# A change to a kernel

A Trainium2 kernel in raw Bass. Each change is traced through the code before it is run; then its result is given, and at the end why.

## The inputs

From the reference program:

~~~python
D_MODEL = 1024
BATCH = 1
SEQ = 256
DEPTH = 2
CTX_LEN = 256
GRID_W = 64
N_MOD = 6
NA_HEADS = 8
NA_HEAD_DIM = 64
NA_WIDTH = NA_HEADS * NA_HEAD_DIM
WIN_R_MAX = 8
WIN_C = 16
QC_BLK = 16
KC_BLK = QC_BLK + WIN_C
DN_HEADS = 4
DN_HEAD_DIM = 128
DN_WIDTH = DN_HEADS * DN_HEAD_DIM
DN_CONV = 5
DN_CHUNK = 64
ROPE_BASE = 10000.0
SC_WIDTH = 512
SC_CONV = 3
N_BRANCH = 3
N_EXPERTS = 16
N_GROUPS = 4
EXPERTS_PER_GROUP = N_EXPERTS // N_GROUPS
TOP_K = 2
D_EXPERT = 512
EPS = 1e-6
NEG_INF = -1e30
P_SIZES = (3 * NA_WIDTH, 3 * DN_WIDTH, DN_WIDTH, 4 * DN_HEADS, 3 * SC_WIDTH, N_BRANCH * D_MODEL)
P_TOTAL = 3 * NA_WIDTH + 3 * DN_WIDTH + DN_WIDTH + 4 * DN_HEADS + 3 * SC_WIDTH + N_BRANCH * D_MODEL
kernel_name = "hybrid_natten_deltanet_shortconv_moe_dit"
_drawn_inputs = setup_inputs
def setup_inputs(seed: int = 0) -> dict:
    key = jax.random.key(seed)
    ks = jax.random.split(key, 32)
    f32 = jnp.float32
    nrm = lambda k, shape, scale: jax.random.normal(k, shape, f32) * scale
    dt = jnp.exp(jax.random.uniform(ks[14], (DEPTH, 2, DN_HEADS), f32, math.log(1e-3), math.log(1e-1)))
    return {
        'x': nrm(ks[0], (BATCH, SEQ, D_MODEL), 1.0),
        'c': nrm(ks[1], (BATCH, D_MODEL), 1.0),
        'ctx': nrm(ks[2], (BATCH, CTX_LEN, D_MODEL), 1.0),
        'c_ctx': nrm(ks[3], (D_MODEL,), 1.0),
        'w_ada': nrm(ks[4], (DEPTH, D_MODEL, N_MOD * D_MODEL), 0.5 * D_MODEL ** -0.5),
        'b_ada': nrm(ks[5], (DEPTH, N_MOD * D_MODEL), 0.02),
        'norm_mix_g': 1.0 + nrm(ks[6], (DEPTH, D_MODEL), 0.02),
        'norm_ffn_g': 1.0 + nrm(ks[7], (DEPTH, D_MODEL), 0.02),
        'w_in': nrm(ks[8], (DEPTH, D_MODEL, P_TOTAL), D_MODEL ** -0.5),
        'na_q_norm_g': 1.0 + nrm(ks[9], (DEPTH, NA_HEAD_DIM), 0.02),
        'na_k_norm_g': 1.0 + nrm(ks[10], (DEPTH, NA_HEAD_DIM), 0.02),
        'na_rpb': nrm(ks[11], (DEPTH, NA_HEADS, 2 * WIN_R_MAX - 1, 2 * WIN_C - 1), 0.1),
        'dn_conv_w': nrm(ks[12], (DEPTH, DN_CONV, 3 * DN_WIDTH), DN_CONV ** -0.5),
        'dn_a_log': jnp.log(jax.random.uniform(ks[13], (DEPTH, 2, DN_HEADS), f32, 1.0, 16.0)),
        'dn_dt_bias': dt + jnp.log(-jnp.expm1(-dt)),
        'dn_out_norm_g': 1.0 + nrm(ks[15], (DEPTH, DN_HEAD_DIM), 0.02),
        'sc_conv_w': nrm(ks[16], (DEPTH, SC_CONV, SC_WIDTH), SC_CONV ** -0.5),
        'w_branch_na': nrm(ks[17], (DEPTH, NA_WIDTH, D_MODEL), NA_WIDTH ** -0.5),
        'w_branch_dn': nrm(ks[18], (DEPTH, DN_WIDTH, D_MODEL), DN_WIDTH ** -0.5),
        'w_branch_sc': nrm(ks[19], (DEPTH, SC_WIDTH, D_MODEL), SC_WIDTH ** -0.5),
        'w_out': nrm(ks[20], (DEPTH, D_MODEL, D_MODEL), D_MODEL ** -0.5),
        'w_router': nrm(ks[21], (D_MODEL, N_EXPERTS), D_MODEL ** -0.5),
        'router_bias': nrm(ks[22], (N_EXPERTS,), 0.01),
        'moe_w_gate': nrm(ks[23], (DEPTH, N_EXPERTS, D_MODEL, D_EXPERT), D_MODEL ** -0.5),
        'moe_w_up': nrm(ks[24], (DEPTH, N_EXPERTS, D_MODEL, D_EXPERT), D_MODEL ** -0.5),
        'moe_w_down': nrm(ks[25], (DEPTH, N_EXPERTS, D_EXPERT, D_MODEL), D_EXPERT ** -0.5),
    }
def setup_inputs(seed=0):
    import zlib
    import numpy as np
    out = dict(_drawn_inputs(seed))
    spreads = {}
    factors = {'na_q_norm_g': 8.0, 'na_k_norm_g': 8.0, 'na_rpb': 32.328, 'dn_out_norm_g': 6.396}
    for name, (base, spread) in spreads.items():
        noise = np.random.default_rng([zlib.crc32(name.encode()), seed]).standard_normal(out[name].shape)
        drawn = base * np.exp(spread * noise) if base else spread * noise
        out[name] = jnp.asarray(drawn.astype(out[name].dtype))
    for name, factor in factors.items():
        out[name] = (out[name] * factor).astype(out[name].dtype)
    return out
~~~

## The kernel

This version passes the check below. Parts that the changes do not touch are left out, as marked.

~~~python
from contextlib import ExitStack
import numpy as np
# ... lines 3 to 8 stand in the diff
AX_X = mybir.AxisListType.X
P = 128
D_MODEL, SEQ, CTX_LEN, DEPTH = 1024, 256, 256, 2
GRID_W = 64
NA_HEADS, NA_D, DN_HEADS, DN_D = 8, 64, 4, 128
WIN_C, WIN_R_MAX = 16, 8
N_EXPERTS, N_GROUPS, D_EXPERT = 16, 4, 512
EPS = 1e-6
NEG_INF = -1e30
TOK = CTX_LEN + SEQ
KT = D_MODEL // P
NTT = TOK // P
RING = 6
CHUNK = 2048
NT = 54
# ... lines 24 to 34 left out
T_OT = 32
T_STATE = 44
T_WORK = ((4, 5, 6, 7, 8, 9, 10, 11), (20, 21, 22, 23, 50, 51, 52, 53))
T_MERGED = 12
T_BR, T_SG = 4, 8
T_ROWS, T_ROUTE = 10, 36
T_MODROW = 24
# ... lines 42 to 47 stand in the diff
TILES_ADA, TILES_IN, TILES_MERGE, TILES_OUT, TILES_EXP = 24, 40, 48, 8, 4
TILES_LAYER = TILES_ADA + TILES_IN + TILES_MERGE + TILES_OUT + N_EXPERTS * TILES_EXP
# ... lines 50 to 55 stand in the diff
    t = TILES_LAYER * l
    for chunks, tiles, of in ((CHUNKS_ADA, TILES_ADA, lambda m: m), (CHUNKS_IN, TILES_IN, lambda m: 2 * m + 1),
                              (CHUNKS_MERGE, TILES_MERGE, lambda m: 8 * (m // 3) + (3, 5, 7)[m % 3]),
# ... lines 59 to 104 left out
    def __init__(self, sem, names, before=0):
        self.sem, self.names, self.seen = sem, names, 0
# ... lines 107 to 110 left out
    def next(self, name):
        assert self.names[self.seen] == name, (self.names[self.seen], name)
        self.seen += 1
        return self.sem
def build(nc, x, c, ctx, c_ctx, w_ada, b_ada, norm_mix_g, norm_ffn_g, w_in, na_q_norm_g, na_k_norm_g, na_rpb,
# ... lines 116 to 122 left out
    comb_rows = nc.dram_tensor("comb_rows", [DEPTH, N_EXPERTS, TOK], F32).ap()
    with ExitStack() as stack:
        def sb(name, shape, dt=F32):
            return stack.enter_context(nc.sbuf_tensor(name, shape, dt))
        def sem(name):
# ... lines 128 to 135 stand in the diff
        col_a = [sb(f"col_a{l}", [P, RA_N]) for l in range(DEPTH)]
        col_b = [sb(f"col_b{l}", [P, RB_N]) for l in range(DEPTH)]
        wab = [sb(f"wab{l}", [P, KT, 16]) for l in range(DEPTH)]
        alog = [sb(f"alog{l}", [P, 8]) for l in range(DEPTH)]
        dtb = [sb(f"dtb{l}", [P, 8]) for l in range(DEPTH)]
        rpb = T[0:NA_HEADS * 15, T_ROWS + 1, 0:P * DEPTH].rearrange("r (l c) -> r l c", l=DEPTH)
# ... lines 142 to 147 stand in the diff
        gdec = sb("gdec", [P, 2, NTT, 4])
        tmp_g = sb("tmp_g", [P, 3, NTT, 8])
        beta = sb("beta", [P, NTT, 8])
        negG = sb("negG", [P, 2, NTT, 4])
        ea = sb("ea", [P, 8])
        zero_row = sb("zero_row", [1, P])
        glast = sb("glast", [P, 2, 4])
        mx = sb("mx", [P, 2, 4])
        rs = T[:, T_ROUTE, :].rearrange("p (i t n) -> p i t n", i=8, t=NTT)
        rcmp = T[:, T_ROUTE + 1, 0:256].rearrange("p (t g i j) -> p t g i j", t=NTT, g=N_GROUPS, i=4)
        combT = T[0:N_EXPERTS, F_COMBT, :]
        pair = T[:, T_ROUTE + 2, 0:128].rearrange("p (t n w) -> p t n w", t=NTT, n=N_EXPERTS)
        slot_comb = sb("slot_comb", [P, N_EXPERTS])
        slot_tok = sb("slot_tok", [P, N_EXPERTS], U32)
        tok_slot = sb("tok_slot", [P, 2, NTT], U32)
        flag = sb("flag", [P, 1], U32)
        bank = [stack.enter_context(nc.psum_tensor(f"bank{i}", [P, 512], F32)) for i in range(8)]
# ... lines 165 to 170 left out
        s_chunk = [sem(f"s_chunk{i}") for i in range(RING)]
        s_tile = [sem(f"s_tile{b}") for b in range(2)]
        s_taken = [sem(f"s_taken{b}") for b in range(2)]
# ... lines 174 to 179 stand in the diff
            links[name] += 1
            ins.then_inc(chain[name], 1)
            eng.wait_ge(chain[name], links[name])
        def line(name, names):
            return Line(sem(name), names)
        shared = {}
        def on(name, names):
            s_, before = shared[name] if name in shared else (sem(name), 0)
# ... lines 188 to 195 stand in the diff
            return tt >= 2 or l < DEPTH - 1
        CH = [[(j, d, (j if d == 0 else (1, 0, 3, 2)[j])) for j in range(4) for d in range(2)] for _ in range(1)][0]
# ... lines 198 to 210 left out
        for l in range(DEPTH):
            e = {}
            n = f"L{l}"
            t0 = 256 if l == DEPTH - 1 else 0
            e["t0"] = t0
# ... lines 216 to 225 stand in the diff
            e["sq"] = on("sq_act", list(range(20)))
            e["st"] = on("st_pe", list(range(20)))
            e["rt"] = on("rt_act", list(range(20)))
            e["nrm"] = on("nrm_dve", list(range(20)))
# ... lines 230 to 258 left out
            e["ra"] = line(n + "router_act", ["sig"])
            e["rd"] = on("router_dve", ["comb", "rk", "ov", "flag", "slots", "back"])
            e["oh"] = on("onehot_dve", list(range(N_EXPERTS)))
            e["ohp"] = line(n + "onehot_pe", list(range(N_EXPERTS)))
# ... lines 263 to 269 stand in the diff
            e["bt"] = line(n + "back_pe", list(range(2 * NTT)))
            e["bx"] = line(n + "back_x_dve", list(range(2 * NTT)))
            e["f_chunk"] = [sem(n + f"f_chunk{i}") for i in range(RING)]
# ... lines 273 to 278 left out
        def chunk_wait(eng, C0, i, per, s):
            assert per % RING == 0 or isinstance(i, int)
            if isinstance(i, int):
                q = C0 + per * i + s
                eng.wait_ge(s_chunk[q % RING], 16 * (q // RING + 1))
# ... lines 284 to 289 stand in the diff
        def _(sp):
            def load(C_, src, k):
                sp.dma_start(w_view(C_, k), src).then_inc(s_chunk[C_ % RING], 16)
            def room(C_):
                if C_ >= RING:
                    u = last_tile_of(C_ - RING)
                    sp.wait_ge(s_tile[u % 2], u // 2 + 1)
            for l in range(DEPTH):
# ... lines 298 to 302 left out
                with sp.Fori(1, CHUNKS_ADA // RING) as i:
                    for s in range(RING):
                        u = TILES_LAYER * l + s
                        sp.wait_ge(s_tile[u % 2], i * (RING // 2) + (u // 2 + 1 - RING // 2))
# ... lines 307 to 367 left out
        def _(pool):
# ... lines 369 to 388 left out
            pool.wait_ge(setup_dve.sem, setup_dve["rpbzero"])
            for l in range(DEPTH):
                pool.dma_start(rpb[:, l, 48:79], na_rpb[l].rearrange("h r c -> (h r) c")).then_inc(s_rpb, 16)
            pool.wait_ge(setup_dve.sem, setup_dve["rpb"])
# ... lines 393 to 395 left out
            for l in range(DEPTH):
# ... lines 397 to 423 left out
                        pool.wait_ge(dd.sem, dd[(j - 1, "S")])
# ... lines 425 to 453 left out
                for n_, tt in enumerate(range(e["t0"] // P, NTT)):
                    if n_ >= 2:
                        pool.wait_ge(e["bt"].sem, 2 * (n_ - 2) + 2)
                    for i in range(2):
                        t_ = T_GATHER + 4 * (n_ % 2) + 2 * i
# ... lines 459 to 475 left out
        def _(pe):
            mm = nc.tensor.matmul
            def tp(out_, in_):
                k = in_.shape[0]
                return nc.tensor.transpose(out_, in_, C[0:k, CA["ident"]][:, 0:k])
            def tile(U0, per, i, j, pairs):
                u = U0 + j
                b = u % 2
                if isinstance(i, int):
                    pe.wait_ge(s_taken[b], (u + per * i) // 2 + 1)
                else:
                    pe.wait_ge(s_taken[b], i * (per // 2) + (u // 2 + 1))
                n = len(pairs)
                for k, (a_, r_) in enumerate(pairs):
                    w_ = r_.shape[1]
                    last = mm(bank[b][:, TOK - w_:TOK], a_, r_, start=(k == 0), stop=(k == n - 1))
                last.then_inc(s_tile[b], 1)
            pe.wait_ge(s_const, 16)
            pe.wait_ge(s_xin, 16 * NTT)
            for k in range(KT):
                if k >= 6:
                    pe.wait_ge(setup_dve.sem, setup_dve[f"x{k - 6}"])
# ... lines 498 to 500 left out
            pe.wait_ge(s_rows, 16 * 12 * DEPTH)
            for i in range(2 * DEPTH):
                rows_, n = ((rows_a, RA_N), (rows_b, RB_N))[i % 2]
                if i >= 2:
# ... lines 505 to 511 stand in the diff
                q = CHUNKS_LAYER * l
                U = TILES_LAYER * l
# ... lines 514 to 533 stand in the diff
                        pe.wait_ge(e[w + "sq"].sem, e[w + "sq"][k])
                        last = mm(bk[:, :], cm("ones"), T[:, k, :], start=(k == 0), stop=(k == KT - 1))
                    last.then_inc(e[w + "ms"].next("ms"), 1)
                mean_square("n1", bank[3])
                pe.wait_ge(e["bias_ld"], 16 * 16)
                for i in range(6):
                    if i >= 4:
                        pe.wait_ge(e["biasm"].sem, e["biasm"][i - 4])
                    mm(bank[4 + i % 4][:, :], cm("flip"), T[:, T_BIAS + i, :], start=True, stop=True).then_inc(e["biasf"].next(i), 1)
                for k in range(KT):
                    pe.wait_ge(e["n1h"].sem, e["n1h"][k])
                with pe.Fori(0, 2) as i:
                    for s in range(6):
                        chunk_wait(pe, q, i, 6, s)
# ... lines 548 to 552 left out
                pe.wait_ge(s_small, 16 * (3 * DEPTH + 2))
# ... lines 554 to 558 left out
                def stat(n_, src, w_, cols):
                    pe.wait_ge(e["sq"].sem, e["sq"][n_])
                    if n_ >= 2:
                        pe.wait_ge(e["rt"].sem, e["rt"][n_ - 2])
                    mm(bank[4 + n_ % 2][:, cols], cm(w_), T[:, T_SQ + n_ % 2, cols], start=True, stop=True)\
                        .then_inc(e["st"].next(n_), 1)
                for s in range(8):
                    chunk_wait(pe, q, 0, 0, s)
# ... lines 567 to 648 left out
                            pe.wait_ge(dd.sem, dd[(j - 1, "S")])
# ... lines 650 to 734 left out
                pe.wait_ge(e["sc"].sem, 1)
# ... lines 736 to 763 left out
                for n_ in range(t0 // 64, 2 * NTT):
                    tt, hf = divmod(n_, 2)
# ... lines 766 to 776 left out
                for x_ in range(N_EXPERTS):
                    pe.wait_ge(e["oh"].sem, e["oh"][x_])
# ... lines 779 to 781 left out
                    last.then_inc(e["ohp"].next(x_), 1)
                pe.wait_ge(e["rd"].sem, e["rd"]["ov"])
                mm(bank[5][:, 256:257], cm("ones"), mx[:, 0, 0:1], start=True, stop=True).then_inc(e["rp"].next("flag"), 1)
                def rows_turned(i, x_, first):
                    if first:
                        pe.wait_ge(e["xg"][i], 16)
# ... lines 788 to 810 stand in the diff
                    pe.wait_ge(s_taken[1], p_ * 4 + (2 * i + U // 2 + 2))
# ... lines 812 to 824 stand in the diff
                with pe.Fori(0, N_EXPERTS // 2 - 1) as p_:
                    expert(p_, 0, False)
# ... lines 827 to 838 left out
                with pe.If(pe.value_load(flag[0:1, 0:1], min_val=0, max_val=1) > 0):
# ... lines 840 to 843 left out
                    with pe.Fori(0, N_EXPERTS) as x_:
                        for s in range(6):
                            pe.wait_ge(e["f_chunk"][s], x_ * 16 + 16)
                            if s == 4:
                                pe.wait_ge(e["f_hid"], x_ * 4 + 8)
                            for m in range(2 if s < 4 else 4):
                                j = 2 * s + m if s < 4 else 4 * s - 8 + m
                                pe.wait_ge(e["f_taken"][j % 2], x_ * 8 + (j // 2 + 1))
# ... lines 852 to 863 left out
        def _(act):
            sc = nc.scalar
            eps = C[:, CA["eps"]]
            act.wait_ge(setup_dve.sem, setup_dve["rows0"])
# ... lines 868 to 873 stand in the diff
                U = TILES_LAYER * l
                lat, full = slice(t0, TOK), slice(0, TOK)
                def taken(u, ins):
                    ins.then_inc(s_taken[u % 2], 1)
# ... lines 878 to 896 stand in the diff
                with act.Fori(0, 2) as i:
                    for j in range(12):
                        cols = lat if j < 4 else full
                        act.wait_ge(s_tile[j % 2], i * 6 + ((U + j) // 2 + 1))
                        taken(j, sc.activation(T[:, bass.ds(i * 12 + j, 1), cols].rearrange("p a b -> p (a b)"), bank[j % 2][:, cols], ACT.Copy))
                U += 24
                act.wait_ge(s_small, 16 * (3 * DEPTH + 2))
                sc.activation(ea[:], alog[l][:], ACT.Exp).then_inc(e["aba"].next("ea"), 1)
                act.wait_ge(e["abd"].sem, e["abd"]["x"])
                sc.activation(tmp_g[:, 1], tmp_g[:, 1], ACT.Exp).then_inc(e["aba"].next("e"), 1)
                act.wait_ge(e["aba"].sem, e["aba"]["e"])
                sc.activation(tmp_g[:, 1], tmp_g[:, 1], ACT.Ln, bias=1.0).then_inc(e["aba"].next("ln"), 1)
                sc.activation(beta[:], ab[:, :, 1, :], ACT.Sigmoid).then_inc(e["aba"].next("sig"), 1)
                def square(n_, src, cols):
                    if n_ >= 2:
                        act.wait_ge(e["st"].sem, e["st"][n_ - 2])
                    sc.activation(T[:, T_SQ + n_ % 2, cols], src, ACT.Square).then_inc(e["sq"].next(n_), 1)
                def root(n_, cols, n):
# ... lines 915 to 917 left out
                    sc.activation(T[:, T_RT + n_ % 2, cols], bank[4 + n_ % 2][:, cols], ACT.Sqrt, bias=eps, scale=1.0 / n)\
                        .then_inc(e["rt"].next(n_), 1)
                for j in range(16):
                    u = U + j
                    dst = T_U + j if j < 12 else T_Z + j - 12
                    if j == 8:
                        for i in range(12):
                            cols = lat if i < 4 else full
                            act.wait_ge(e["conv"].sem, e["conv"][i])
                            sc.activation(T[:, T_DQ + i, cols], T[:, T_DQ + i, cols], ACT.Silu).then_inc(e["silu"].next(i), 1)
# ... lines 928 to 943 left out
                        act.wait_ge(e["sc"].sem, 1)
                        act.wait_ge(e["biasm"].sem, 6)
                    act.wait_ge(e["tp"].sem, e["tp"][n_])
# ... lines 947 to 950 left out
                for n_ in range(N + 1):
# ... lines 952 to 960 left out
                    if n_ >= 1:
# ... lines 962 to 967 left out
                        sc.activation(T[:, T_PT + m_ % 2, 0:keys], bank[4 + m_ % 2][:, 0:keys], ACT.Copy).then_inc(e["aC"].next(m_), 1)
                for j, d, tt in CH:
# ... lines 970 to 974 left out
                    sc.activation(wt[1], bank[2 + 3 * d][:, :], ACT.Exp).then_inc(da.next((j, "eg")), 1)
                    sc.activation(wt[0], wt[0], ACT.Exp).then_inc(da.next((j, "DT")), 1)
# ... lines 977 to 981 left out
                for n_ in range(TILES_MERGE):
                    u = U + n_
                    r_, m_ = divmod(n_, 8)
                    act.wait_ge(s_tile[u % 2], u // 2 + 1)
                    if r_:
                        act.wait_ge(e["mgd"].sem, e["mgd"][4 * (r_ - 1) + m_ % 4])
                    if m_ < 4:
                        sc.activation(T[:, T_BR + m_, lat], bank[u % 2][:, lat], ACT.Copy).then_inc(s_taken[u % 2], 1)
                    else:
                        sc.activation(T[:, T_SG + m_ - 4, lat], bank[u % 2][:, lat], ACT.Sigmoid).then_inc(s_taken[u % 2], 1)
                U += TILES_MERGE + TILES_OUT
                act.wait_ge(s_taken[0], U // 2 + 1)
                act.wait_ge(s_taken[1], U // 2 + 1)
                squares("n2")
                act.wait_ge(e["rp"].sem, e["rp"]["logits"])
                sc.activation(rs[:, 0, t0 // P:, :], bank[4][:, 0:64].rearrange("p (t n) -> p t n", t=4)[:, t0 // P:, :], ACT.Sigmoid)\
                    .then_inc(e["ra"].next("sig"), 1)
# ... lines 999 to 1017 stand in the diff
                expert(N_EXPERTS // 2 - 1, 0, False)
                expert(N_EXPERTS // 2 - 1, 1, True)
                act.wait_ge(e["rd"].sem, e["rd"]["flag"])
                with act.If(act.value_load(flag[0:1, 0:1], min_val=0, max_val=1) > 0):
                    with act.Fori(0, N_EXPERTS) as x_:
                        for f in range(4):
                            j = (0, 1, 4, 5)[f]
                            act.wait_ge(e["f_tile"][j % 2], x_ * 8 + (j // 2 + 1))
                            act.wait_ge(e["f_hid"], x_ * 4 + (f + 1))
                            sc.activation(T[:, F_MSG + f, lat], bank[j % 2][:, lat], ACT.Silu).then_inc(e["f_taken"][j % 2], 1)
# ... lines 1028 to 1031 left out
        def _(dve):
            ve = nc.vector
            def lk(ins):
                link(dve, "dve", ins)
            ve.memset(zero_row[:], 0.0)
            ve.memset(rpb[:], 0.0).then_inc(setup_dve.next("rpbzero"), 1)
            dve.wait_ge(s_rpb, 16 * DEPTH)
            ve.tensor_scalar(rpb[:], rpb[:], 1.0 / NA_SCALE, None, ALU.mult).then_inc(setup_dve.next("rpb"), 1)
            for k in range(KT):
                dve.wait_ge(setup_pe.sem, setup_pe[f"x{k}"])
                ve.tensor_copy(X[:, k, :], bank[2 + k % 6][:, :]).then_inc(setup_dve.next(f"x{k}"), 1)
            for i in range(2 * DEPTH):
# ... lines 1044 to 1049 stand in the diff
                e = ev[l]
                t0 = e["t0"]
                U = TILES_LAYER * l
# ... lines 1053 to 1066 stand in the diff
                        for n_, (s0, v) in enumerate(segs_):
                            last = ve.tensor_scalar(H[:, k, s0:s0 + 256], H[:, k, s0:s0 + 256], gain[:, k, v:v + 1],
                                                    mod[:, sh_at + k, v:v + 1], ALU.mult, ALU.add)
                        last.then_inc(e[w + "h"].next(k), 1)
                norm("n1", 8, 0, RA_MIX, allsegs)
                for i in range(6):
                    dve.wait_ge(e["biasf"].sem, e["biasf"][i])
                    ve.tensor_tensor(T[:, T_BIAS + i, :].rearrange("p (n c) -> p n c", c=64), bank[4 + i % 4][:, :].rearrange("p (n c) -> p n c", c=64),
                                     C[:, CA["win"]].unsqueeze(1).broadcast_to([P, 8, 64]), ALU.add).then_inc(e["biasm"].next(i), 1)
# ... lines 1076 to 1104 left out
                def normed(n_, i_, cols, g, rope):
                    dve.wait_ge(e["rt"].sem, e["rt"][n_])
                    rt_ = T[:, T_RT + n_ % 2, cols]
                    lk(ve.reciprocal(rt_, rt_))
                    if rope:
                        dve.wait_ge(e["rot"].sem, e["rot"][n_ - 8])
                        dve.wait_ge(e["silu"].sem, e["silu"][11])
                        t_ = T[:, i_, 256:512]
# ... lines 1113 to 1146 left out
                for n_ in range(N + 2):
                    if n_ < N:
                        qt, h = items[n_]
                        keys = CTX_LEN if qt < 2 else TOK
                        b_ = bank[2 + n_ % 2]
                        dve.wait_ge(e["aS"].sem, e["aS"][n_])
                        if qt >= 2:
                            t_ = qt - 2
# ... lines 1155 to 1250 left out
                                ve.tensor_copy(v4(S), bk[1]).then_inc(dd.next((j, "S")), 1)
# ... lines 1252 to 1268 left out
                    dve.wait_ge(e["rt"].sem, e["rt"][n_])
# ... lines 1270 to 1275 left out
                for r_ in range(6):
                    hf, b = divmod(r_, 3)
# ... lines 1278 to 1332 left out
                ve.tensor_copy(pair[:, tr, :, 1], R_(7)).then_inc(e["rd"].next("comb"), 1)
# ... lines 1334 to 1336 left out
                ve.tensor_scalar(R_(3), R_(3), -1.0, None, ALU.add).then_inc(e["rd"].next("rk"), 1)
                dve.wait_ge(e["rd"].sem, e["rd"]["rk"])
                lk(ve.tensor_scalar(R_(4), R_(3), CAPACITY - 0.5, None, ALU.is_ge))
                ve.tensor_reduce(mx[:, 0, 0:1], rs[:, 4, tr, :].rearrange("p t n -> p (t n)"), AX_X, ALU.add).then_inc(e["rd"].next("ov"), 1)
                for x_ in range(N_EXPERTS):
                    if x_ >= 2:
                        dve.wait_ge(e["ohp"].sem, e["ohp"][x_ - 2])
                    oh_ = T[:, T_ONEHOT + x_ % 2, :].rearrange("p (t s) -> p t s", t=NTT)[:, tr]
                    ve.tensor_tensor(oh_, cm("iota").unsqueeze(1).broadcast_to([P, nt, P]), R_(3)[:, :, x_:x_ + 1].broadcast_to([P, nt, P]),
                                     ALU.is_equal).then_inc(e["oh"].next(x_), 1)
# ... lines 1347 to 1354 left out
                lk(ve.scalar_tensor_tensor(out=R_(5), in0=R_(1), scalar=1.0, in1=R_(2), op0=ALU.add, op1=ALU.mult))
                lk(ve.tensor_reduce(mx[:, 0:1, :].rearrange("p a b -> p (a b)")[:, 0:nt], R_(5), AX_X, ALU.max))
                ve.tensor_scalar(tok_slot[:, 0, tr], mx[:, 0, 0:nt], -1.0, float(ZERO_ROW), ALU.add, ALU.min)
                lk(ve.scalar_tensor_tensor(out=R_(5), in0=R_(2), scalar=-8.0 * ZERO_ROW, in1=R_(1), op0=ALU.mult, op1=ALU.add))
# ... lines 1359 to 1378 stand in the diff
                expert(N_EXPERTS // 2 - 1, 0, False)
                expert(N_EXPERTS // 2 - 1, 1, True)
                U += N_EXPERTS * TILES_EXP
                n_tt = NTT - t0 // P
                def both_added(n_):
                    dve.wait_ge(e["bg"][n_ % 2], 32 * (n_ // 2 + 1))
                    for hf in range(2):
                        if n_ >= 2:
                            dve.wait_ge(e["bt"].sem, 2 * (n_ - 2) + hf + 1)
                        t_ = T_GATHER + 4 * (n_ % 2) + hf
                        ve.tensor_tensor(T[:, t_, :], T[:, t_, :], T[:, t_ + 2, :], ALU.add).then_inc(e["bs"].sem, 1)
                both_added(0)
                for n_ in range(n_tt):
# ... lines 1392 to 1395 left out
                    for hf in range(2):
                        dve.wait_ge(e["bt"].sem, 2 * n_ + hf + 1)
# ... lines 1398 to 1453 left out
~~~

## The check

Each version is built for the chip and then run in the instruction-level simulator with its race detector on. The run must end, and the outputs must be finite and agree with the reference within bounds. A version can fail by a data race, a semaphore race, a deadlock, NaN or inf, wrong values, a read of memory that it has not written, or a refusal by the build. The simulator fills memory that was never written with NaN and refuses most reads of bytes that still belong to an earlier tile.

## Change 1, to the kernel above

~~~diff
--- before.py
+++ after.py
@@ -3,6 +3,7 @@
 import concourse.bass as bass
 from concourse import mybir
 F32 = mybir.dt.float32
+F32R = mybir.dt.float32r
 U32 = mybir.dt.uint32
 ALU = mybir.AluOpType
 ACT = mybir.ActivationFunctionType
@@ -42,6 +43,9 @@
 T_XROW, T_XT, T_MSG, T_HID, T_HT, T_Y = 0, 4, 8, 10, 12, 14
 T_HROW, T_GATHER = 24, 24
 T_ONEHOT = 18
+T_HI_ADA, N_HI_ADA = 12, 3
+T_HI_EXP, N_HI_EXP = 32, 4
+T_XT_LO, T_HT_LO = 48, 52
 F_HID, F_MSG, F_ACC, F_CB, F_COMBT = 0, 8, 12, 20, 22
 RA_B, RA_MIX, RA_FFN, RA_C, RA_N = 0, 48, 56, 64, 80
 RB_CONV, RB_SC, RB_OUT, RB_QG, RB_KG, RB_N = 0, 60, 72, 73, 74, 75
@@ -50,6 +54,7 @@
 CHUNKS_ADA, CHUNKS_IN, CHUNKS_MERGE, CHUNKS_OUT, CHUNKS_EXP = 24, 20, 18, 4, 6
 CAPACITY = P
 ZERO_ROW = N_EXPERTS * CAPACITY
+SPLIT_LAYER = CHUNKS_ADA + N_EXPERTS * CHUNKS_EXP
 CHUNKS_LAYER = CHUNKS_ADA + CHUNKS_IN + CHUNKS_MERGE + CHUNKS_OUT + N_EXPERTS * CHUNKS_EXP
 def last_tile_of(q):
     l, m = divmod(q, CHUNKS_LAYER)
@@ -128,8 +133,12 @@
             return stack.enter_context(nc.semaphore(name))
         X = sb("X", [P, KT, TOK])
         H = sb("H", [P, KT, TOK])
+        w_at = nc.sbuf_base
         W = sb("W", [P, RING, CHUNK])
+        W_R = nc.alloc_sbuf_tensor_at("W_R", [P, RING, CHUNK], F32R, offset=w_at)
+        t_at = nc.sbuf_base
         T = sb("T", [P, NT, TOK])
+        T_R = nc.alloc_sbuf_tensor_at("T_R", [P, NT, TOK], F32R, offset=t_at)
         C = sb("C", [P, NCONST])
         rows_a = [T[0:RA_N, T_ROWS, P * l:P * l + P] for l in range(DEPTH)]
         rows_b = [T[0:RB_N, T_ROWS, P * (2 + l):P * (3 + l)] for l in range(DEPTH)]
@@ -142,6 +151,7 @@
         wrt = sb("wrt", [P, KT, N_EXPERTS])
         rbias = sb("rbias", [P, N_EXPERTS])
         silu_c = sb("silu_c", [P, KT, 2])
+        silu_r = sb("silu_r", [P, KT, 4], F32R)
         mod = sb("mod", [P, 48, 2])
         gain = sb("gain", [P, KT, 2])
         ab = sb("ab", [P, NTT, 2, 8])
@@ -174,6 +184,7 @@
         s_const, s_xin, s_rows, s_small, s_rpb, s_rpb_out, s_out = (sem(n) for n in (
             "s_const", "s_xin", "s_rows", "s_small", "s_rpb", "s_rpb_out", "s_out"))
         s_turned, s_store = sem("s_turned"), sem("s_store")
+        s_hi, s_lo = sem("s_hi"), sem("s_lo")
         chain = {n: sem(f"s_{n}_chain") for n in ("dve", "act", "pool")}
         links = {n: 0 for n in chain}
         def link(eng, name, ins):
@@ -188,8 +199,8 @@
             shared[name] = s_, before + len(names)
             return Line(s_, names, before)
         setup_pe = line("setup_pe", [f"x{i}" for i in range(8)] + [f"rows{i}" for i in range(2 * DEPTH)])
-        setup_dve = line("setup_dve", ["rpbzero", "rpb"] + [f"x{i}" for i in range(8)] + [f"rows{i}" for i in range(2 * DEPTH)])
-        setup_act = line("setup_act", ["silu_c"])
+        setup_dve = line("setup_dve", ["rpbzero", "rpb"] + [f"x{i}" for i in range(8)] + [f"rows{i}" for i in range(2 * DEPTH)] + ["silu_r"])
+        setup_act = line("setup_act", ["silu_c", "silu_hi"])
         def names_na(l):
             return [(qt, h) for qt in range(2 if l == DEPTH - 1 else 0, NTT) for h in range(NA_HEADS)]
         def need_o(l, tt):
@@ -216,10 +227,10 @@
             e["modr"] = line(n + "modrow_pe", ["mod"])
             e["mod"] = on("mod_dve", ["mod", "gain1", "gain2"])
             for w in ("n1", "n2"):
-                e[w + "sq"] = on(w + "sq_act", list(range(KT)))
-                e[w + "ms"] = line(n + w + "ms_pe", ["ms"])
-                e[w + "rt"] = line(n + w + "rt_act", ["rt"])
-                e[w + "h"] = on(w + "h_dve", list(range(KT)))
+                e[w + "sq"] = on("norm_sq_act", list(range(KT)))
+                e[w + "ms"] = on("norm_ms_pe", ["ms"])
+                e[w + "rt"] = on("norm_rt_act", ["rt"])
+                e[w + "h"] = on("norm_h_dve", list(range(KT)))
             e["ab"] = on("ab_pe", ["ab", "G"])
             e["abd"] = on("ab_dve", ["ab", "x", "beta_g", "negG"])
             e["aba"] = on("ab_act", ["ea", "e", "ln", "sig"])
@@ -263,7 +274,7 @@
             e["xg"] = [sem(n + f"xg{i}") for i in range(2)]
             e["xt"] = sem(n + "xt_pe")
             e["xca"], e["xcd"] = sem(n + "xc_act"), sem(n + "xc_dve")
-            e["ht"], e["hc"] = sem(n + "ht_pe"), sem(n + "hc_act")
+            e["ht"], e["hc"], e["hcd"] = sem(n + "ht_pe"), sem(n + "hc_act"), sem(n + "hc_dve")
             e["yst"] = [sem(n + f"yst{i}") for i in range(2)]
             e["bg"] = [sem(n + f"back{i}") for i in range(2)]
             e["bs"] = line(n + "back_dve", list(range(2 * NTT)))
@@ -284,6 +295,13 @@
             else:
                 q = C0 + s
                 eng.wait_ge(s_chunk[q % RING], i * (16 * per // RING) + 16 * (q // RING + 1))
+        def hi_view(C_, k, t_hi, n_hi):
+            b_ = t_hi + 4 * (C_ % n_hi)
+            return T_R[:, b_:b_ + 4, :].rearrange("p a b -> p (a b)").rearrange("p (k n) -> p k n", k=k)
+        def lo_view(C_, k):
+            return W_R[:, C_ % RING, :].rearrange("p (k n) -> p k n", k=k)
+        def flat(ap):
+            return ap.rearrange("p a b -> p (a b)")
         def w_view(C_, k):
             return W[:, C_ % RING, :].rearrange("p (k n) -> p k n", k=k)
         @block.sync
@@ -505,7 +523,7 @@
                     pe.wait_ge(setup_dve.sem, setup_dve[f"rows{i - 2}"])
                 tp(bank[i % 2][:, 0:n], rows_[i // 2]).then_inc(setup_pe.next(f"rows{i}"), 1)
             pe.wait_ge(setup_dve.sem, setup_dve[f"rows{2 * DEPTH - 1}"])
-            pe.wait_ge(setup_act.sem, 1)
+            pe.wait_ge(setup_dve.sem, setup_dve["silu_r"])
             for l in range(DEPTH):
                 e = ev[l]
                 t0 = e["t0"]
@@ -514,20 +532,23 @@
                 lat, full = slice(t0, TOK), slice(0, TOK)
                 if l:
                     pe.wait_ge(ev[l - 1]["x2"].sem, 1)
+                K = SPLIT_LAYER * l
                 with pe.Fori(0, CHUNKS_ADA // RING) as i:
                     for s in range(RING):
-                        chunk_wait(pe, q, i, RING, s)
+                        pe.wait_ge(s_lo, i * RING + (K + s + 1))
                         b = (U + s) % 2
                         pe.wait_ge(s_taken[b], i * (RING // 2) + ((U + s) // 2 + 1))
                         for k in range(KT):
-                            last = mm(bank[b][0:2, 0:256], silu_c[:, k, :], w_view(q + s, KT)[:, k, :], start=(k == 0), stop=(k == KT - 1))
+                            mm(bank[b][0:4, 0:256], silu_r[:, k, :], hi_view(q + s, KT, T_HI_ADA, N_HI_ADA)[:, k, :], start=(k == 0), stop=False)
+                            last = mm(bank[b][0:4, 0:256], silu_r[:, k, :], lo_view(q + s, KT)[:, k, :], start=False, stop=(k == KT - 1))
                         last.then_inc(s_tile[b], 1)
+                K += CHUNKS_ADA
                 q += CHUNKS_ADA
                 U += TILES_ADA
                 for b in range(2):
                     pe.wait_ge(s_taken[b], U // 2 + 1)
                 for i in range(48):
-                    last = tp(bank[2][:, 2 * i:2 * i + 2], T[0:2, T_MODROW + i // 4, P * (i % 4):P * (i % 4) + P])
+                    last = tp(bank[2][:, 4 * i:4 * i + 4], T[0:4, T_MODROW + i // 4, P * (i % 4):P * (i % 4) + P])
                 last.then_inc(e["modr"].next("mod"), 1)
                 def mean_square(w, bk):
                     for k in range(KT):
@@ -788,23 +809,24 @@
                         pe.wait_ge(e["hrc"].sem, 2 * NTT - t0 // 64)
                     else:
                         pe.wait_ge(e["xg"][i], (x_ - i) * 8 + 16)
-                        pe.wait_ge(e["xca"], x_)
                         pe.wait_ge(e["xcd"], x_)
                     for hf in range(2):
                         for k in range(4):
                             last = tp(bank[2 + hf][:, P * k:P * k + P], T[:, T_XROW + 2 * i + hf, P * k:P * k + P])
                         last.then_inc(e["xt"], 1)
                 def expert(p_, i, tail):
-                    xt = T[:, T_XT + 2 * i:T_XT + 2 * i + 2, :].rearrange("p a (k s) -> p (a k) s", k=4)
-                    pe.wait_ge(e["xca"], p_ * 2 + (i + 1))
+                    xt, xt_lo = (T_R[:, t_ + 2 * i:t_ + 2 * i + 2, :].rearrange("p a (k s) -> p (a k) s", k=4) for t_ in (T_XT, T_XT_LO))
                     pe.wait_ge(e["xcd"], p_ * 2 + (i + 1))
                     for t_ in range(2):
                         pe.wait_ge(s_taken[t_], p_ * 4 + (2 * i + (U + t_) // 2 + 1))
                         for c_ in range(2):
                             C_ = q + 6 * i + 2 * t_ + c_
-                            pe.wait_ge(s_chunk[C_ % RING], p_ * 32 + 16 * (C_ // RING + 1))
+                            pe.wait_ge(s_lo, p_ * 12 + (K + 6 * i + 2 * t_ + c_ + 1))
+                            w_hi, w_lo = hi_view(C_, 4, T_HI_EXP, N_HI_EXP), lo_view(C_, 4)
                             for k in range(4):
-                                last = mm(bank[t_][:, :], xt[:, 4 * c_ + k, :], w_view(C_, 4)[:, k, :], start=(c_ + k == 0), stop=(c_ + k == 4))
+                                mm(bank[t_][:, :], xt[:, 4 * c_ + k, :], w_hi[:, k, :], start=(c_ + k == 0), stop=False)
+                                mm(bank[t_][:, :], xt[:, 4 * c_ + k, :], w_lo[:, k, :], start=False, stop=False)
+                                last = mm(bank[t_][:, :], xt_lo[:, 4 * c_ + k, :], w_hi[:, k, :], start=False, stop=(c_ + k == 4))
                         last.then_inc(s_tile[t_], 1)
                     if not tail:
                         rows_turned(1 - i, p_ * 2 + (i + 1), False)
@@ -812,13 +834,17 @@
                     for k in range(4):
                         last = tp(bank[4 + i][:, P * k:P * k + P], T[:, T_HID + i, P * k:P * k + P])
                     last.then_inc(e["ht"], 1)
-                    pe.wait_ge(e["hc"], p_ * 2 + (i + 1))
+                    pe.wait_ge(e["hcd"], p_ * 2 + (i + 1))
                     for t_ in range(2):
                         C_ = q + 6 * i + 4 + t_
                         pe.wait_ge(s_taken[t_], p_ * 4 + (2 * i + (U + 2 + t_) // 2 + 1))
-                        pe.wait_ge(s_chunk[C_ % RING], p_ * 32 + 16 * (C_ // RING + 1))
+                        pe.wait_ge(s_lo, p_ * 12 + (K + 6 * i + 4 + t_ + 1))
+                        w_hi, w_lo = hi_view(C_, 4, T_HI_EXP, N_HI_EXP), lo_view(C_, 4)
                         for k in range(4):
-                            last = mm(bank[t_][:, :], T[:, T_HT + i, P * k:P * k + P], w_view(C_, 4)[:, k, :], start=(k == 0), stop=(k == 3))
+                            h_hi, h_lo = T_R[:, T_HT + i, P * k:P * k + P], T_R[:, T_HT_LO + i, P * k:P * k + P]
+                            mm(bank[t_][:, :], h_hi, w_hi[:, k, :], start=(k == 0), stop=False)
+                            mm(bank[t_][:, :], h_hi, w_lo[:, k, :], start=False, stop=False)
+                            last = mm(bank[t_][:, :], h_lo, w_hi[:, k, :], start=False, stop=(k == 3))
                         last.then_inc(s_tile[t_], 1)
                 rows_turned(0, 0, True)
                 pe.wait_ge(e["rd"].sem, e["rd"]["flag"])
@@ -868,6 +894,8 @@
             for v in range(2):
                 last = sc.activation(silu_c[:, :, v], col_a[0][:, RA_C + 8 * v:RA_C + 8 * v + 8], ACT.Silu)
             last.then_inc(setup_act.next("silu_c"), 1)
+            act.wait_ge(setup_act.sem, setup_act["silu_c"])
+            sc.activation(silu_r[:, :, 0:2], silu_c[:], ACT.Copy).then_inc(setup_act.next("silu_hi"), 1)
             for l in range(DEPTH):
                 e = ev[l]
                 t0 = e["t0"]
@@ -878,19 +906,28 @@
                 def squares(w):
                     for k in range(KT):
                         sc.activation(T[:, k, :], X[:, k, :], ACT.Square).then_inc(e[w + "sq"].next(k), 1)
-                    act.wait_ge(e[w + "ms"].sem, 1)
+                    act.wait_ge(e[w + "ms"].sem, e[w + "ms"]["ms"])
                     sc.activation(T[:, 8, :], bank[3][:, :], ACT.Sqrt, bias=eps, scale=1.0 / D_MODEL).then_inc(e[w + "rt"].next("rt"), 1)
                 if l == 0:
                     act.wait_ge(setup_dve.sem, setup_dve["x7"])
                 else:
                     act.wait_ge(ev[l - 1]["x2"].sem, 1)
-                with act.Fori(0, CHUNKS_ADA // RING) as i:
+                q = CHUNKS_LAYER * l
+                def high(C_, t_hi, n_hi):
+                    sc.activation(flat(hi_view(C_, 4, t_hi, n_hi)), flat(w_view(C_, 4)), ACT.Copy).then_inc(s_hi, 1)
+                for s in range(RING):
+                    chunk_wait(act, q, 0, 0, s)
+                    if s >= N_HI_ADA:
+                        act.wait_ge(s_tile[(U + s - N_HI_ADA) % 2], (U + s - N_HI_ADA) // 2 + 1)
+                    high(q + s, T_HI_ADA, N_HI_ADA)
+                with act.Fori(1, CHUNKS_ADA // RING) as i:
                     for s in range(RING):
-                        b = (U + s) % 2
-                        act.wait_ge(s_tile[b], i * (RING // 2) + ((U + s) // 2 + 1))
-                        sc.activation(T[0:2, bass.ds(i * (RING // 2) + (T_MODROW + s // 2), 1), 256 * (s % 2):256 * (s % 2) + 256].rearrange("p a b -> p (a b)"),
-                                      bank[b][0:2, 0:256], ACT.Copy).then_inc(s_taken[b], 1)
+                        chunk_wait(act, q, i, RING, s)
+                        u = U + s - N_HI_ADA + RING
+                        act.wait_ge(s_tile[u % 2], i * (RING // 2) + (u // 2 + 1 - RING // 2))
+                        high(q + s, T_HI_ADA, N_HI_ADA)
                 U += TILES_ADA
+                q += CHUNKS_LAYER - N_EXPERTS * CHUNKS_EXP
                 squares("n1")
                 act.wait_ge(e["n1h"].sem, e["n1h"][KT - 1])
                 act.wait_ge(s_rpb_out, 16 * DEPTH)
@@ -999,19 +1036,37 @@
                 for n_ in range(t0 // 64, 2 * NTT):
                     act.wait_ge(e["hr"].sem, n_ + 1 - t0 // 64)
                     sc.activation(T[:, T_HROW + n_, :], bank[6 + n_ % 2][:, :], ACT.Copy).then_inc(e["hrc"].sem, 1)
-                act.wait_ge(e["xt"], 1)
-                sc.activation(T[:, T_XT, :], bank[2][:, :], ACT.Copy).then_inc(e["xca"], 1)
+                for s in range(N_HI_EXP):
+                    act.wait_ge(s_chunk[(q + s) % RING], 16 * ((q + s) // RING + 1))
+                    high(q + s, T_HI_EXP, N_HI_EXP)
+                def rows_hi(i, n_):
+                    for hf in range(2):
+                        act.wait_ge(e["xt"], n_ + hf)
+                        sc.activation(T_R[:, T_XT + 2 * i + hf, :], bank[2 + hf][:, :], ACT.Copy).then_inc(e["xca"], 1)
+                rows_hi(0, 1)
+                def chunk_hi(p_, c_):
+                    C_ = q + c_
+                    act.wait_ge(s_chunk[C_ % RING], p_ * 32 + 16 * (C_ // RING + 1))
+                    high(C_, T_HI_EXP, N_HI_EXP)
                 def expert(p_, i, tail):
                     act.wait_ge(s_tile[0], p_ * 4 + (2 * i + U // 2 + 1))
                     sc.activation(T[:, T_MSG + i, :], bank[0][:, :], ACT.Silu).then_inc(s_taken[0], 1)
+                    chunk_hi(p_, 6 * i + 4)
+                    chunk_hi(p_, 6 * i + 5)
                     if not tail:
-                        act.wait_ge(e["xt"], p_ * 4 + (2 * i + 3))
-                        sc.activation(T[:, T_XT + 2 * (1 - i), :], bank[2][:, :], ACT.Copy).then_inc(e["xca"], 1)
+                        rows_hi(1 - i, p_ * 4 + (2 * i + 3))
                     act.wait_ge(e["ht"], p_ * 2 + (i + 1))
-                    sc.activation(T[:, T_HT + i, :], bank[4 + i][:, :], ACT.Copy).then_inc(e["hc"], 1)
+                    sc.activation(T_R[:, T_HT + i, :], bank[4 + i][:, :], ACT.Copy).then_inc(e["hc"], 1)
+                    if not tail:
+                        chunk_hi(p_, 6 * i + 6)
+                        chunk_hi(p_, 6 * i + 7)
+                        act.wait_ge(s_tile[0], p_ * 4 + (2 * i + U // 2 + 2))
+                        chunk_hi(p_, 6 * i + 8)
                     act.wait_ge(s_tile[1], p_ * 4 + (2 * i + U // 2 + 2))
                     act.wait_ge(e["yst"][i], p_ * 16 + 16)
                     sc.activation(T[:, T_Y + 2 * i + 1, :], bank[1][:, :], ACT.Copy).then_inc(s_taken[1], 1)
+                    if not tail:
+                        chunk_hi(p_, 6 * i + 9)
                 with act.Fori(0, N_EXPERTS // 2 - 1) as p_:
                     expert(p_, 0, False)
                     expert(p_, 1, False)
@@ -1044,6 +1099,8 @@
                 dst = ((col_a, RA_N), (col_b, RB_N))[i % 2]
                 dve.wait_ge(setup_pe.sem, setup_pe[f"rows{i}"])
                 ve.tensor_copy(dst[0][i // 2][:, :], bank[i % 2][:, 0:dst[1]]).then_inc(setup_dve.next(f"rows{i}"), 1)
+            dve.wait_ge(setup_act.sem, setup_act["silu_hi"])
+            ve.tensor_tensor(silu_r[:, :, 2:4], silu_c[:], silu_r[:, :, 0:2], ALU.subtract).then_inc(setup_dve.next("silu_r"), 1)
             for b in range(2):
                 ve.memset(mx[:, b, :], 0.0).then_inc(s_taken[b], 1)
             for l in range(DEPTH):
@@ -1053,14 +1110,40 @@
                 lat, full = slice(t0, TOK), slice(0, TOK)
                 segs = [(s0, v) for s0, v in ((0, 1), (CTX_LEN, 0)) if s0 >= t0]
                 allsegs = [(0, 1), (CTX_LEN, 0)]
+                q, K = CHUNKS_LAYER * l, SPLIT_LAYER * l
+                def low(C_, t_hi, n_hi):
+                    w_ = flat(w_view(C_, 4))
+                    ve.tensor_tensor(flat(lo_view(C_, 4)), w_, flat(hi_view(C_, 4, t_hi, n_hi)), ALU.subtract).then_inc(s_lo, 1)
+                def mod_row(i, s):
+                    b = (U + s) % 2
+                    dve.wait_ge(s_tile[b], i * (RING // 2) + ((U + s) // 2 + 1))
+                    tile_ = T[0:4, T_MODROW + i * (RING // 2) + s // 2, :] if isinstance(i, int) else \
+                        flat(T[0:4, bass.ds(i * (RING // 2) + (T_MODROW + s // 2), 1), :])
+                    ve.tensor_copy(tile_[:, 256 * (s % 2):256 * (s % 2) + 256], bank[b][0:4, 0:256]).then_inc(s_taken[b], 1)
+                dve.wait_ge(s_hi, K + 1)
+                low(q, T_HI_ADA, N_HI_ADA)
+                n_ = CHUNKS_ADA // RING - 1
+                with dve.Fori(0, n_) as i:
+                    for s in range(RING):
+                        dve.wait_ge(s_hi, i * RING + (K + s + 2))
+                        low(q + s + 1, T_HI_ADA, N_HI_ADA)
+                        mod_row(i, s)
+                for s in range(RING):
+                    if s < RING - 1:
+                        dve.wait_ge(s_hi, n_ * RING + K + s + 2)
+                        low(q + s + 1, T_HI_ADA, N_HI_ADA)
+                    mod_row(n_, s)
                 U += TILES_ADA
+                K += CHUNKS_ADA
+                q += CHUNKS_LAYER - N_EXPERTS * CHUNKS_EXP
                 dve.wait_ge(e["modr"].sem, 1)
-                lk(ve.tensor_tensor(mod[:], bank[2][:, 0:96].rearrange("p (n v) -> p n v", v=2),
-                                    col_a[l][:, RA_B:RA_B + 48].unsqueeze(2).broadcast_to([P, 48, 2]), ALU.add))
+                rows4 = bank[2][:, 0:192].rearrange("p (n v) -> p n v", v=4)
+                lk(ve.tensor_tensor(mod[:], rows4[:, :, 0:2], col_a[l][:, RA_B:RA_B + 48].unsqueeze(2).broadcast_to([P, 48, 2]), ALU.add))
+                lk(ve.tensor_tensor(mod[:], rows4[:, :, 2:4], mod[:], ALU.add))
                 def norm(w, sc_at, sh_at, row, segs_):
                     lk(ve.scalar_tensor_tensor(out=gain[:], in0=mod[:, sc_at:sc_at + 8, :], scalar=1.0,
                                                in1=col_a[l][:, row:row + 8].unsqueeze(2).broadcast_to([P, 8, 2]), op0=ALU.add, op1=ALU.mult))
-                    dve.wait_ge(e[w + "rt"].sem, 1)
+                    dve.wait_ge(e[w + "rt"].sem, e[w + "rt"]["rt"])
                     lk(ve.reciprocal(T[:, 9, :], T[:, 8, :]))
                     for k in range(KT):
                         lk(ve.tensor_tensor(H[:, k, :], X[:, k, :], T[:, 9, :], ALU.mult))
@@ -1359,20 +1442,38 @@
                 lk(ve.tensor_reduce(mx[:, 1, 0:nt], R_(5), AX_X, ALU.min))
                 ve.tensor_scalar(tok_slot[:, 1, tr], mx[:, 1, 0:nt], 8.0 * ZERO_ROW, float(ZERO_ROW), ALU.add, ALU.min)\
                     .then_inc(e["rd"].next("back"), 1)
-                dve.wait_ge(e["xt"], 2)
-                ve.tensor_copy(T[:, T_XT + 1, :], bank[3][:, :]).then_inc(e["xcd"], 1)
+                def chunk_lo(p_, c_):
+                    dve.wait_ge(s_hi, p_ * 12 + (K + c_ + 1))
+                    low(q + c_, T_HI_EXP, N_HI_EXP)
+                def rows_lo(i, n_):
+                    for hf in range(2):
+                        dve.wait_ge(e["xca"], n_ + hf)
+                        last = ve.tensor_tensor(T_R[:, T_XT_LO + 2 * i + hf, :], bank[2 + hf][:, :], T_R[:, T_XT + 2 * i + hf, :], ALU.subtract)
+                    last.then_inc(e["xcd"], 1)
+                for s in range(N_HI_EXP):
+                    chunk_lo(0, s)
+                rows_lo(0, 1)
                 def expert(p_, i, tail):
+                    chunk_lo(p_, 6 * i + 4)
+                    chunk_lo(p_, 6 * i + 5)
                     dve.wait_ge(s_taken[0], p_ * 4 + (2 * i + U // 2 + 2))
                     dve.wait_ge(s_tile[1], p_ * 4 + (2 * i + U // 2 + 1))
                     comb = slot_comb[:, 2 * p_ + i:2 * p_ + i + 1] if isinstance(p_, int) else slot_comb[:, bass.ds(p_ * 2 + i, 1)]
                     ve.scalar_tensor_tensor(out=T[:, T_HID + i, :], in0=bank[1][:, :], scalar=comb, in1=T[:, T_MSG + i, :],
                                             op0=ALU.mult, op1=ALU.mult).then_inc(s_taken[1], 1)
                     if not tail:
-                        dve.wait_ge(e["xt"], p_ * 4 + (2 * i + 4))
-                        ve.tensor_copy(T[:, T_XT + 2 * (1 - i) + 1, :], bank[3][:, :]).then_inc(e["xcd"], 1)
+                        rows_lo(1 - i, p_ * 4 + (2 * i + 3))
+                    dve.wait_ge(e["hc"], p_ * 2 + (i + 1))
+                    ve.tensor_tensor(T_R[:, T_HT_LO + i, :], bank[4 + i][:, :], T_R[:, T_HT + i, :], ALU.subtract).then_inc(e["hcd"], 1)
+                    if not tail:
+                        chunk_lo(p_, 6 * i + 6)
+                        chunk_lo(p_, 6 * i + 7)
                     dve.wait_ge(s_tile[0], p_ * 4 + (2 * i + U // 2 + 2))
                     dve.wait_ge(e["yst"][i], p_ * 16 + 16)
                     ve.tensor_copy(T[:, T_Y + 2 * i, :], bank[0][:, :]).then_inc(s_taken[0], 1)
+                    if not tail:
+                        chunk_lo(p_, 6 * i + 8)
+                        chunk_lo(p_, 6 * i + 9)
                 with dve.Fori(0, N_EXPERTS // 2 - 1) as p_:
                     expert(p_, 0, False)
                     expert(p_, 1, False)
~~~

### Trace

1. The hunks, in order.
- Constants: `F32R`; `T_HI_ADA, N_HI_ADA = 12, 3`; `T_HI_EXP, N_HI_EXP = 32, 4`; `T_XT_LO, T_HT_LO = 48, 52`; `SPLIT_LAYER`.
- Allocation: `W_R` and `T_R` are F32R names over the bytes of `W` and `T`; `silu_r` is [P, 8, 4].
- Semaphores: `s_hi`, `s_lo`, `hcd`. The norm lines become shared across layers and across n1/n2. Setup lines gain `silu_r` and `silu_hi`.
- Helpers: `hi_view`, `lo_view`, `flat`.
- PE: ada matmuls use hi and lo, with 4 output rows in banks 0/1, and the transposes write bank 2 columns 0..191. Expert matmuls become three products in banks 0/1, waiting on `s_lo`, `xcd`, `hcd`.
- ACT: writes `silu_r[0:2]`, the hi chunks, the hi rows and hi hidden. The mod rows leave ACT.
- DVE: writes `silu_r[2:4]`, the lo chunks in place in W, the mod rows, the four-row sum, and the lo rows and lo hidden.

2. Setup. `silu_r[:, :, 0:2]` is written by ACT after `silu_c`. DVE waits `silu_hi`, writes columns 2:4 and increments `silu_r`. PE waits `setup_dve["silu_r"]`, the last name on that line. Both halves exist before the first read.

3. Ada counts, l=0, K=0. ACT raises `s_hi` once per chunk: 24 ada chunks. DVE does chunk 0 first, then chunk s+1 in trip i after `i*6 + s + 2`. The last trip covers i=3 with s=0..4, so chunks 1..23 are done. PE waits `s_lo >= i*6 + s + 1`. Experts add 96, so 24+96 = 120 = `SPLIT_LAYER`. For l=1, K=120 matches.

4. Ada hi slots. `q` is 0 or 162, both multiples of 3 and 6, and each trip advances 6 chunks, so the `q+s` slots repeat correctly inside the loop. Chunk 3 reuses T 12..15 of chunk 0 and waits for tile U+0. In trip i=1, s=0: u = U+3, value `3 + (u//2+1-3)`; for U=0 this is 2 on `s_tile[1]`, tile 3 exactly. Correct.

5. Can ada deadlock? Hi 3 needs tile 0, tile 0 needs lo 0, which needs hi 0. Tile 2 needs `s_taken[0]` from `mod_row(0)`, which sits after `low(1)`, needing hi 1 only. In the middle, `low(s+1)` needs hi s+1, which needs tile s-2, whose bank was released by `mod_row(s-4)`. No cycle.

6. Do T 12..23 hold anything live in the ada phase? The rows are at T 10 and rpb at T 11. T_BIAS is not printed, but the w_in copies fill T 0..23 before attention uses the bias, so it cannot lie there. In layer 1, ACT waits `x2` of layer 0. The mod rows occupy T 24..35, disjoint from 12..23. Closed as far as the printed lines go.

7. In-place lo. `low` reads W and hi and writes the same W bytes elementwise. ACT's read of W precedes `s_hi`. The reload waits for `s_tile`, which follows PE's `s_lo` wait. Ordered.

8. Shared norm lines. The waits changed from 1 to `e[w+"ms"]["ms"]` and `e[w+"rt"]["rt"]`. Creation order n1, n2 per layer equals execution order. The four-row transposes fill 48*4 = 192 columns, read as `rows4[.., 0:2]` and `[.., 2:4]`. Consistent.

9. Expert hi slots inside the loop. Chunk 4 reuses chunk 0's slot after `s_tile[0]` of the first tile, which read chunks 0 and 1. Chunks 6 and 7 reuse 2 and 3 after `ht`, and PE issues those transposes after both first tiles, its matmuls completing in order per the Trainium skill's TensorE page. Chunk 8 waits the down tile on bank 0, chunk 9 the one on bank 1. With 12 chunks per trip, a multiple of 4 and of 6, the dynamic trips keep their slots. Row halves: `rows_hi` waits `xt` at n_ and n_+1, and DVE waits `xca` at the same counts; `xcd` is raised once per expert, matching PE's `p_*2+i+1`. Closed.

10. First expert hi chunks. They go to T 32..47. What lives there? `T_ROUTE = 36`: `rs = T[:, T_ROUTE, :]`, `rcmp` at T 37, `pair` at T 38. For l=0, q = 162-96 = 66. Chunks 66, 67, 68, 69 have C%4 = 2, 3, 0, 1, giving T 40, 44, 32, 36. For l=1, q = 228 and chunks 228..231 give T 32, 36, 40, 44. In both layers one of the four copies covers T 36..39, all three router tiles.

11. What orders that write after the router? ACT's order is: `rs[:, 0, ...]` Sigmoid (`ra` sig), then the loop `act.wait_ge(e["hr"].sem, n_ + 1 - t0 // 64)` with T_HROW copies, then
`for s in range(N_HI_EXP): act.wait_ge(s_chunk[...])` and `high(q + s, ...)`. The former `act.wait_ge(e["xt"], 1)` followed the gather; the new `rows_hi(0, 1)` keeps that wait but stands after the four copies.

12. Could `hr` itself come late enough? On PE the hr loop `for n_ in range(t0 // 64, 2 * NTT)` precedes `for x_ in range(N_EXPERTS): pe.wait_ge(e["oh"].sem, e["oh"][x_])`. Some lines between are not printed, but everything in that loop is ahead of `ohp` 0. DVE's `oh` 2 waits `ohp` 0, then reads `R_(3)` of `rs`, and so on through x_ = 15. So DVE still reads T 36 after PE has passed the whole hr loop. Later DVE reads `R_(1)`, `R_(2)` and writes `R_(5)` for `tok_slot`, up to `"back"`. Nothing DVE does there waits on ACT's `s_hi`; its first such wait is `chunk_lo(0, 0)` after `"back"`.

13. Could the chunk wait hold ACT back? Chunk 69 needs chunk 63's last tile. Chunks 62..65 are the w_out ones, and ACT already waited `s_taken` for U past TILES_OUT before `squares("n2")`. So the loads of 66..69 depend on nothing in the router and may already be done. `s_chunk` gives no order against DVE.

14. Effect: ACT overwrites `rs` (ranks, masks, the R_(i) values) at T 36 and `pair` at T 38 with weight values while DVE and PE are reading them. No semaphore path from DVE's `"back"`, or from PE's last onehot matmul, reaches ACT before `high`. The accesses are unordered whatever the timing. A race detector working on ordering meets this in layer 0, before any output can be compared.

15. Remaining places. T_XT_LO 48..51 is first written by DVE itself after its router work. T_HT_LO 52..53 likewise. T 44..45 (`T_STATE`) and T 32..35 (`T_OT`) belong to phases finished before n2. The F_ tiles of the overflow path are 0..23 and outside the expert hi slots. The F32R operands reach PE only from F32R outputs of ACT or DVE.

16. Weighing. Counts, slots inside the loops and the ada phase hold. The prologue of the expert phase does not: hi copies into T 36..39 have no wait on the router's end. Wrong values could follow from the same fault, but the unordered access exists on every schedule and is met first. The forecast is a data race.

Verdict before the run: it fails with a data race (chance of passing: 4 in 100).

### Result

The version failed with a data race.

~~~text
RaceCondition: Single-core race (core 0)
WRITE(T_R_50) without proper synchronization with prior op READ(T) which is DVE instruction #819, but this WRITE is only synchronized with DVE instructions through #790.
Prior Instruction I-11079 : DVE TensorTensor wait:S[s_dve_chain]>=263 out=[dt.float32@T_set+18816:[[27648, 128], [1, 64]]] in=[dt.float32@T_set+18560:[[27648, 128], [1, 64]], dt.float32@T_set+18432:[[27648, 128], [1, 64]]] op=AluOpType.mult  update:S[s_dve_chain]++1
Current Instruction I-8456 : ACT Activation wait:S[s_chunk3]>=192 out=[dt.float32r@T_R_50_set+18432:[[27648, 128], [1, 2048]]] in=[dt.float32@W_set+6144:[[12288, 128], [1, 2048]], 0, 1, 0] func=ActivationFunctionType.Copy  update:S[s_hi]++1
~~~

## Trying a fix

Steps 10 to 14 found this: I-8456 copies chunk 69 to offset 18432, tile 36, while DVE #819, I-11079, reads router rows there, synchronized only through #790. ACT must await `rd` "back" and, for PE's reads, the last `ohp`, before all four prologue copies.

~~~diff
--- before.py
+++ after.py
@@ -1037,4 +1037,6 @@
                     act.wait_ge(e["hr"].sem, n_ + 1 - t0 // 64)
                     sc.activation(T[:, T_HROW + n_, :], bank[6 + n_ % 2][:, :], ACT.Copy).then_inc(e["hrc"].sem, 1)
+                act.wait_ge(e["rd"].sem, e["rd"]["back"])
+                act.wait_ge(e["ohp"].sem, e["ohp"][N_EXPERTS - 1])
                 for s in range(N_HI_EXP):
                     act.wait_ge(s_chunk[(q + s) % RING], 16 * ((q + s) // RING + 1))
~~~

DVE raises "back" after its last printed router operation, and the last `ohp` follows PE's onehot reads, so both readers precede the copies. Neither printed path needs a prologue high copy, and the `hr` loop stays ahead of the waits, so no cycle is seen. The main risk is a left-out later reader of tiles 32 to 47, perhaps in the overflow path, or a second hidden race or a numeric fault. Passing remains the likelier result. Chance of passing: 77 in 100.

The patched version passed the check.

The run confirms that ACT's waits on `rd` "back" and the last `ohp` remove the reported race; neither wait was tested alone, and the patched version was not run on a chip. What PE reads in the one-hot loop, and DVE's lines around "slots", stand in left-out lines, so it is not shown that the wait on `ohp` is needed beside the one on "back". On the path that ran it cures the fault, and it keeps the whole change. "Before all four prologue copies" is more than needed: in layer 0, chunks 66 to 68 miss T 36..39, and as far as the printed names go the waits could stand before chunk 69. In layer 1 chunk 228 misses them, and the waits could stand before chunk 229. That overlap with the router is given up.

## Why change 1 failed

The deciding rule comes from the message: a write by one engine and another engine's access to the same bytes, with no ordering between them, are refused. A wait on the weight load orders the source, not the tiles written. Before the change ACT copied no weights to T 36..39 here, as T_HI_EXP did not exist. The Trainium skill's architecture page calls unsynchronised access to the same memory a real hazard between engines. A chip could therefore replace router values with weights (not run).

The trace in hindsight. The forecast was right. Step 10 decided it, with steps 11 to 13, which find no wait that puts the write behind the router.

Step 15 is false in "The F_ tiles of the overflow path are 0..23": the highest printed is `F_COMBT` = 22, used as one tile, so no printed F_ name takes T 23. The conclusion that they lie outside the hi slots still holds for the expert hi slots.

Step 6 inferred where T_BIAS cannot lie, as its value is not printed; the run of the patched version shows no fault there in the simulator. Step 12 rested partly on left-out DVE and PE lines; the message bears out its conclusion for the reported DVE read.

The trace named no second fault, and the run of the patched version showed none.

To carry over. When a change gives a new ring of buffers a range of tiles in a shared scratch tensor, list every other name in that range. For the ring's first fills, find the ordering that puts them after the last use of each name still live there; it may be a chain of waits. A wait on the source load does not by itself order the destination.
